# A change to a kernel

A Trainium2 kernel in raw Bass. Each change is traced through the code before it is run; then its result is given, and at the end why.

## The inputs

From the reference program:

~~~python
D_MODEL = 1024
BATCH = 1
SEQ = 256
DEPTH = 1
HEAD_DIM = 64
SCALE = HEAD_DIM ** -0.5
NSA_HEADS = 8
NSA_GROUPS = 2
NSA_HPG = NSA_HEADS // NSA_GROUPS
CMP_LEN = 32
CMP_STRIDE = 16
CMP_HIDDEN = 128
SEL_BLOCK = 64
SEL_TOPN = 8
WINDOW = 256
WIN_QBLOCK = 128
MOBA_HEADS = 4
MOBA_BLOCK = 256
MOBA_TOPK = 3
MEM_LEN = 256
MEM_HEADS = 4
GATHER_QCHUNK = 32
N_BRANCHES = 3
D_FF = -(-8 * D_MODEL // (3 * 256)) * 256
REL_BUCKETS = 32
REL_MAX_DIST = 128
N_BIAS_HEADS = NSA_HEADS + MOBA_HEADS
RMS_EPS = 1e-6
NEG_INF = -1e30
FORCE_SCORE = 1e4
NSA_Q_W = NSA_HEADS * HEAD_DIM
NSA_KV_W = NSA_GROUPS * HEAD_DIM
NSA_GATE_W = NSA_HEADS * 3
MOBA_W = MOBA_HEADS * HEAD_DIM
MEM_W = MEM_HEADS * HEAD_DIM
SPLIT_SIZES = (NSA_Q_W,) + (NSA_KV_W,) * 6 + (NSA_GATE_W,) + (MOBA_W,) * 3 + (MEM_W,) + (D_MODEL,) * N_BRANCHES
IN_WIDTH = sum(SPLIT_SIZES)
kernel_name = 'hybrid_nsa_moba_memory_block'
_drawn_inputs = setup_inputs
def setup_inputs(seed: int = 0) -> dict:
    key = jax.random.key(seed)
    ks = jax.random.split(key, 24)
    def nrm(k, shape, scale):
        return jax.random.normal(k, shape, jnp.float32) * scale
    def gain(k):
        return 1.0 + 0.05 * jax.random.normal(k, (DEPTH, D_MODEL), jnp.float32)
    return {
        'x': nrm(ks[0], (BATCH, SEQ, D_MODEL), 1.0),
        'mem': nrm(ks[1], (BATCH, MEM_LEN, D_MODEL), 1.0),
        'rel_bias': nrm(ks[2], (REL_BUCKETS, N_BIAS_HEADS), 0.1),
        'pre_mix_g': gain(ks[3]),
        'mem_norm_g': gain(ks[4]),
        'post_mix_g': gain(ks[5]),
        'w_in': nrm(ks[6], (DEPTH, D_MODEL, IN_WIDTH), D_MODEL ** -0.5),
        'cmp_pos_k': nrm(ks[7], (DEPTH, CMP_LEN, HEAD_DIM), 0.02),
        'cmp_w1_k': nrm(ks[8], (DEPTH, CMP_LEN * HEAD_DIM, CMP_HIDDEN), (CMP_LEN * HEAD_DIM) ** -0.5),
        'cmp_w2_k': nrm(ks[9], (DEPTH, CMP_HIDDEN, HEAD_DIM), CMP_HIDDEN ** -0.5),
        'cmp_pos_v': nrm(ks[10], (DEPTH, CMP_LEN, HEAD_DIM), 0.02),
        'cmp_w1_v': nrm(ks[11], (DEPTH, CMP_LEN * HEAD_DIM, CMP_HIDDEN), (CMP_LEN * HEAD_DIM) ** -0.5),
        'cmp_w2_v': nrm(ks[12], (DEPTH, CMP_HIDDEN, HEAD_DIM), CMP_HIDDEN ** -0.5),
        'w_mem_kv': nrm(ks[13], (DEPTH, D_MODEL, 2 * MEM_W), D_MODEL ** -0.5),
        'w_nsa_o': nrm(ks[14], (DEPTH, NSA_Q_W, D_MODEL), NSA_Q_W ** -0.5),
        'w_moba_o': nrm(ks[15], (DEPTH, MOBA_W, D_MODEL), MOBA_W ** -0.5),
        'w_mem_o': nrm(ks[16], (DEPTH, MEM_W, D_MODEL), MEM_W ** -0.5),
        'w_mix_out': nrm(ks[17], (DEPTH, D_MODEL, D_MODEL), D_MODEL ** -0.5),
        'pre_ffn_g': gain(ks[18]),
        'post_ffn_g': gain(ks[19]),
        'w_ffn_gate': nrm(ks[20], (DEPTH, D_MODEL, D_FF), D_MODEL ** -0.5),
        'w_ffn_up': nrm(ks[21], (DEPTH, D_MODEL, D_FF), D_MODEL ** -0.5),
        'w_ffn_down': nrm(ks[22], (DEPTH, D_FF, D_MODEL), D_FF ** -0.5),
    }
def setup_inputs(seed=0):
    import zlib
    import numpy as np
    out = dict(_drawn_inputs(seed))
    spreads = {}
    factors = {'mem_norm_g': 2.885, 'cmp_pos_k': 64.0, 'cmp_pos_v': 14.984, 'rel_bias': 3.505}
    for name, (base, spread) in spreads.items():
        noise = np.random.default_rng([zlib.crc32(name.encode()), seed]).standard_normal(out[name].shape)
        drawn = base * np.exp(spread * noise) if base else spread * noise
        out[name] = __import__('jax').numpy.asarray(drawn.astype(out[name].dtype))
    for name, factor in factors.items():
        out[name] = (out[name] * factor).astype(out[name].dtype)
    return out
~~~

## The kernel

This version passes the check below. Parts that the changes do not touch are left out, as marked.

~~~python
from contextlib import ExitStack
import concourse.bass as bass
from concourse import mybir
F32 = mybir.dt.float32
F32R = mybir.dt.float32r
ALU = mybir.AluOpType
ACT = mybir.ActivationFunctionType
AX = mybir.AxisListType.X
P = 128
SEQ = 256
TILES = SEQ // P
D = 1024
KD = D // P
HD = 64
SCALE = HD ** -0.5
NSA_H, GROUPS, HPG = 8, 2, 4
# ... lines 17 to 24 left out
KF = D_FF // P
# ... lines 26 to 28 left out
C_QM, C_KM, C_VM, C_QX, C_GATES = 1304, 1560, 1816, 2072, 2328
ATT_W = C_GATES
SLICE = 512
# ... lines 32 to 42 stand in the diff
G_W, BP_W = 512, 384
def job_plan():
    jobs = []
# ... lines 46 to 59 left out
def build_layer(nc, a, out, g_scratch):
# ... lines 61 to 63 left out
    outf = out[0].rearrange("(t p) d -> p t d", p=P)
    def rows(name):
        return a[name][0].rearrange("(k p) n -> p k n", p=P)
    w_in, w_memkv = rows("w_in"), rows("w_mem_kv")
    w_nsa, w_moba, w_mem, w_mix = rows("w_nsa_o"), rows("w_moba_o"), rows("w_mem_o"), rows("w_mix_out")
    w_gate, w_up, w_down = rows("w_ffn_gate"), rows("w_ffn_up"), rows("w_ffn_down")
    with ExitStack() as ctx:
# ... lines 71 to 74 left out
        def sem(name):
            return ctx.enter_context(nc.semaphore(name))
# ... lines 77 to 79 left out
        xh = sb("xh", [P, KD, SEQ], F32R)
        xl = sb("xl", [P, KD, SEQ], F32R)
        xs = sb("xs", [P, TILES, D])
        const0 = sb("const0", [P, P + TILES])
        ident, row_any = const0[:, 0:P], const0[:, P:P + TILES]
        grows = sb("grows", [3 * KD, P])
        gcol = sb("gcol", [P, 3 * KD])
        gpost = sb("gpost", [P, D])
        eps = sb("eps", [P, 1])
        ssq = sb("ssq", [P, 8, TILES])
        part = sb("part", [P, 2, 2, TILES])
        rstd = sb("rstd", [P, 8, TILES])
        small = sb("small", [P, 64])
# ... lines 93 to 96 left out
        gates = sb("gates", [P, TILES, 3 * D])
        with ExitStack() as s:
            w1 = sb("w1", [P, 2, PAIRS, CMP_HID], F32, s)
        oh = sb("oh", [P, 8, SEQ], F32R)
        ol = sb("ol", [P, 8, SEQ], F32R)
# ... lines 102 to 134 left out
        with late:
            ah = sb("ah", [P, KF, SEQ], F32R, late)
            al = sb("al", [P, KF, SEQ], F32R, late)
            yb = sb("yb", [P, TILES, D], F32, late)
            tmp = sb("tmp", [P, TILES, SLICE], F32, late)
            silu = sb("silu", [P, TILES, GU_W], F32, late)
            act_tok = sb("act_tok", [P, TILES, GU_W], F32, late)
        acc = psum("acc", [P, 2, TILES, 512])
# ... lines 143 to 148 left out
        lo_done = sem("lo_done")
        mm_done = sem("mm_done")
        acc0_done = sem("acc0_done")
        ev = [sem("ev0"), sem("ev1")]
# ... lines 153 to 155 left out
        reld, cmpd, gpostd, g_stored, bp_d, out_d = (sem("reld"), sem("cmpd"), sem("gpostd"), sem("g_stored"),
                                                     sem("bp_d"), sem("out_d"))
        dve_c, act_c = sem("dve_c"), sem("act_c")
        ssq_done = sem("ssq_done")
        root_done = sem("root_done")
        rstd_done = sem("rstd_done")
        tp_done, th_done, tl_done = sem("tp_done"), sem("th_done"), sem("tl_done")
        pre_pe, pre_dve, pre_act = sem("pre_pe"), sem("pre_dve"), sem("pre_act")
        grow_done = sem("grow_done")
        tb_pe, tb_ev = sem("tb_pe"), [sem("tb_ev0"), sem("tb_ev1")]
        qk_pe, qk_ev = sem("qk_pe"), [sem("qk_ev0"), sem("qk_ev1")]
        cmp_g, cmp_pe, cmp_dve, cmp_act = sem("cmp_g"), sem("cmp_pe"), sem("cmp_dve"), sem("cmp_act")
        s_done, x_done, e_done, r_done, p_done = (sem("s_done"), sem("x_done"), sem("e_done"), sem("r_done"),
                                                  sem("p_done"))
        t_done, te_done, pv_done = sem("t_done"), sem("te_done"), sem("pv_done")
# ... lines 171 to 178 stand in the diff
            return ATT_TAIL if v // 4 == B_ATT + 4 else SLICE
        def prob_cols(kind, t):
            if kind == "mem":
# ... lines 182 to 187 left out
        def _(sp):
# ... lines 189 to 196 left out
            def plain(u, src, k0, c0, w=SLICE):
                unit(u, u % RAW, [(raw[:, u % RAW, :, 0:w], src[:, k0:k0 + 4, c0:c0 + w])])
            for c in range(2):
                sp.dma_start(mems[:, :, SLICE * c:SLICE * c + SLICE], memf[:, :, SLICE * c:SLICE * c + SLICE]).then_inc(memd[c], 16)
            sp.dma_start(raw[:, 0, 0:2, :], w_memkv[:, 0:2, 0:SLICE]).then_inc(sub0d, 16)
            sp.dma_start(raw[:, 0, 2:4, :], w_memkv[:, 2:4, 0:SLICE]).then_inc(loaded[0], 32)
            plain(1, w_memkv, 4, 0)
            sp.dma_start(xs[:], xf).then_inc(xd, 16)
            plain(2, w_in, 0, 0)
            plain(3, w_in, 4, 0)
            sp.wait_ge(grow_done, 2)
            sp.dma_start(g_scratch, grow[:]).then_inc(g_stored, 16)
            sp.wait_ge(g_stored, 16)
            sp.dma_start(bp[:], bass.AP(g_scratch.tensor, 0, [[1, P], [G_W, BIAS_H], [1, BP_W]])).then_inc(bp_d, 16)
            u = 4
            for b in range(1, 5):
# ... lines 213 to 223 stand in the diff
            for n in range(2):
                plain(u, w_nsa, 0, SLICE * n)
                u += 1
# ... lines 227 to 230 left out
            def gate_up(i, j):
                for half in range(2):
                    u, slot = U_GU + 2 * i + half, (2 * j + half) % RAW
# ... lines 234 to 240 left out
            for j in range(2 * KF // 4):
                u = U_DOWN + j
                cut = []
                for c in (0, 2):
# ... lines 245 to 254 stand in the diff
            nc.gpsimd.memset(hidv[:], 0.0).then_inc(zeroed, 1)
            nc.gpsimd.memset(vcz[:], 0.0).then_inc(zeroed, 1)
            pool.wait_ge(bp_d, 16)
            for kv, name in enumerate(("cmp_w1_k", "cmp_w1_v")):
# ... lines 259 to 262 left out
            nc.gpsimd.dma_start(gpost[:], bass.AP(a["post_mix_g"].tensor, 0, [[0, P], [1, D]])).then_inc(gpostd, 16)
            pool.wait_ge(cmp_pe, 1)
            nc.gpsimd.memset(pcz[:], 0.0).then_inc(zeroed, 1)
            for n, (kind, *_r) in enumerate(jobs):
                pool.wait_ge(r_done, n + 1)
                for t in range(TILES):
                    lo, hi = prob_cols(kind, t)
# ... lines 270 to 277 stand in the diff
            for i, name in enumerate(("mem_norm_g", "pre_mix_g", "pre_ffn_g")):
                nc.scalar.dma_start(grows[KD * i:KD * i + KD, :], a[name][0].rearrange("(k p) -> k p", p=P)).then_inc(gaind[min(i, 1)], 16)
                if i == 0:
# ... lines 281 to 296 left out
            def hi_to(v_end):
                while split[0] <= min(v_end, 2 * UNITS - 1):
                    v = split[0]
                    u = v // 2
                    hi(v, u % RAW, v % 2, width(v), 32 * (u // RAW + 1))
                    split[0] += 1
            chain = [0]
            def link(ins):
                chain[0] += 1
                ins.then_inc(act_c, 1)
                act.wait_ge(act_c, chain[0])
            def wait_block(b, t, v_last):
                if t == 0:
                    act.wait_ge(acc0_done, b + 1)
                else:
                    act.wait_ge(mm_done, v_last + 1)
            def round_hi(r, j):
# ... lines 314 to 331 stand in the diff
            hi_to(4)
            act.wait_ge(ssq_done, 2)
            roots(0)
            hi_to(5)
            for t in range(TILES):
                nc.scalar.activation(junk[:, 2 + t], xs[:, t], ACT.Square, accum_out=ssq[:, 1, t:t + 1]).then_inc(ssq_done, 1)
# ... lines 338 to 340 left out
            def evac_cols(b):
                v_last = 4 * b + 3
# ... lines 343 to 345 left out
                if b == 0:
                    dst, i, w = kvm[:, 0, :], 0, SLICE
                else:
                    w = ATT_TAIL if b == 5 else SLICE
                    dst, i = pat[:, 0, SLICE * (b - 1):SLICE * (b - 1) + w], 1
                src = acc[:, b % 2, 0, 0:w]
                if b == B_ATT:
                    dst, src = pair_queries(dst, src)
# ... lines 354 to 374 left out
            nc.scalar.activation(hx[:, 2, :], hx[:, 1, :], ACT.Tanh, scale=0.7978845608028654).then_inc(cmp_act, 1)
            evac_cols(4)
            act.wait_ge(ev[0], B_ATT + 3)
            act.wait_ge(ev[1], B_ATT + 3)
            nc.scalar.activation(gsig[:], pat[:, :, C_GN:C_GN + 3 * NSA_H], ACT.Tanh, scale=0.5).then_inc(cmp_act, 1)
            hi_to(24)
            evac_qk(6)
# ... lines 382 to 391 stand in the diff
                act.wait_ge(t_done, t_count(n))
                if n >= 2:
                    act.wait_ge(pv_done, n - 1)
                w = 512 if jobs[n][0] == "mem" else 384
                nc.scalar.activation(pts[:, n % 2, 0:w], ptb[:, 0:w], ACT.Copy).then_inc(te_done, 1)
            def evac_o(n):
                if ends_pair(n):
                    act.wait_ge(pv_done, n + 1)
                    nc.scalar.activation(oh[:, pair_of(n), :], ob[:, 0:256], ACT.Copy).then_inc(oh_done, 1)
            for n in range(JOBS + 2):
                hi_to(V_GATE + n + AHEAD)
                if n < JOBS:
                    kind = jobs[n][0]
                    act.wait_ge(x_done, n + 1)
                    src = sbank if kind == "mem" else sx
                    if n >= 2:
                        act.wait_ge(t_done, t_count(n - 2))
                    for t in range(TILES):
                        lo, hic = prob_cols(kind, t)
                        ins = nc.scalar.activation(sx[:, n % 2, lo:hic], src[:, n % 2, lo:hic], ACT.Exp,
# ... lines 412 to 419 stand in the diff
                if 1 <= n <= JOBS:
                    evac_pt(n - 1)
                if n >= 2:
                    evac_o(n - 2)
            hi_to(V_NSA + 2 + AHEAD)
            for j in range(2):
                round_hi(2, j)
            hi_to(V_MIX + AHEAD)
# ... lines 428 to 448 stand in the diff
            roots(3)
            nc.scalar.preload_act_table(ACT.Silu)
            def ffn_hi(i, j, s):
                v = V_GU + AHEAD + s + 4 * i
                vj = AHEAD + s + 4 * j
                hi(v, (vj // 2) % RAW, vj % 2, SLICE, ((V_GU + vj) // 2 // RAW + 1) * 32 + (i - j) * 16)
            def ffn_ah(i):
                act.wait_ge(at_done, i + 1)
# ... lines 457 to 463 stand in the diff
                    if t == 0:
                        act.wait_ge(acc0_done, i + (B_GU + 1))
                    else:
                        act.wait_ge(mm_done, i * 4 + (V_GU + 4))
# ... lines 468 to 474 stand in the diff
                    ffn_act(it * 2 + (1 + j), 1 - j, False)
            split[0] = V_GU + 4 * GU_BLOCKS + AHEAD
            hi_to(V_DOWN + 2 + AHEAD)
            ffn_ah(GU_BLOCKS - 1)
            nc.scalar.preload_act_table(ACT.Sqrt)
# ... lines 480 to 490 stand in the diff
            def lo(v, slot, half, w):
                dve.wait_ge(hi_done, v + 1)
                k = (2 * slot + half) % SUBS
                nc.vector.tensor_tensor(wl[:, k, :, 0:w], raw[:, slot, 2 * half:2 * half + 2, 0:w],
                                        wh[:, k, :, 0:w].bitcast(F32), ALU.subtract).then_inc(lo_done, 1)
            def lo_to(v_end):
                while split[0] <= min(v_end, 2 * UNITS - 1):
                    v = split[0]
                    lo(v, v // 2 % RAW, v % 2, width(v))
                    split[0] += 1
            chain = [0]
            def link(ins):
                chain[0] += 1
                ins.then_inc(dve_c, 1)
                dve.wait_ge(dve_c, chain[0])
            def wait_block(b, t, v_last):
                if t == 0:
                    dve.wait_ge(acc0_done, b + 1)
                else:
                    dve.wait_ge(mm_done, v_last + 1)
            def round_lo(r, j):
# ... lines 512 to 521 stand in the diff
            nc.vector.memset(eps[:], EPS).then_inc(pre_dve, 1)
            dve.wait_ge(pre_pe, 1)
            nc.vector.tensor_copy(gcol[:, 0:KD], acc[:, 1, 1, 0:KD]).then_inc(pre_dve, 1)
            def reciprocals(i, slot):
                nc.vector.reciprocal(rstd[:, slot, :], small[:, 2 * i:2 * i + 2]).then_inc(rstd_done, 1)
            for j in range(4):
                round_lo(0, j)
                lo_to(j)
                if j == 1:
                    dve.wait_ge(pre_pe, 2)
                    nc.vector.tensor_copy(gcol[:, KD:3 * KD], acc[:, 1, 1, P + KD:P + 3 * KD]).then_inc(pre_dve, 1)
# ... lines 533 to 550 left out
            def evac_cols(b):
                v_last = 4 * b + 3
                lo_to(v_last + AHEAD)
                wait_block(b, 1, v_last)
                if b == 0:
                    dst, i, w = kvm[:, 1, :], 0, SLICE
                else:
                    w = ATT_TAIL if b == 5 else SLICE
                    dst, i = pat[:, 1, SLICE * (b - 1):SLICE * (b - 1) + w], 1
                src = acc[:, b % 2, 1, 0:w]
                if b == B_ATT:
                    dst, src = pair_queries(dst, src)
# ... lines 563 to 586 left out
            for kv in range(2):
                for g in range(GROUPS):
                    for jj in range(2):
                        src = qkt[HD * g:HD * g + HD, QK_KC + kv, jj:jj + 1]
                        pos = post[HD * g:HD * g + HD, kv, jj:jj + 1]
                        ins = nc.vector.tensor_tensor(
# ... lines 593 to 628 left out
            for g, bank in enumerate((ob, ptb)):
                hs = slice(HPG * g, HPG * g + HPG)
                ins = nc.vector.tensor_tensor(xc[:, :, hs, 0:NCMP],
                                              bank[:, 0:P].rearrange("p (t h c) -> p t h c", t=2, h=HPG)[:, :, :, 0:NCMP],
                                              tbc[:, :, hs, 0:NCMP], ALU.add)
            link(ins)
            link(nc.vector.tensor_reduce(cst[:, 0, :], x16, AX, ALU.max))
            m16 = cst[:, 0, :]
            nc.vector.tensor_tensor(x16, x16, bass.AP(m16.tensor, m16.offset, [m16.ap[0], [1, 16], [0, NCMP]]), ALU.subtract).then_inc(cmp_dve, 1)
# ... lines 638 to 657 stand in the diff
                    dve.wait_ge(s_done, n + 1)
                    if kind == "mem":
                        link(nc.vector.tensor_reduce(jst[:, 0, n, :], sbank[:, n % 2].rearrange("p (t k) -> p t k", t=2), AX, ALU.max))
                    else:
                        if n >= 2:
                            dve.wait_ge(t_done, t_count(n - 2))
                        for t in range(TILES):
                            c0, c1 = prob_cols(kind, t)
                            nc.vector.tensor_tensor(sx[:, n % 2, c0:c1], sbank[:, n % 2, c0:c1], tb[:, bh, 128 * (1 - t):256], ALU.add).then_inc(dve_c, 1)
# ... lines 667 to 685 left out
                if n == 0:
# ... lines 687 to 691 left out
                    for t in range(TILES):
                        f8 = cst[:, 3, NSA_H * t:NSA_H * t + NSA_H]
                        ins = nc.vector.scalar_tensor_tensor(
                            pcz[:, t].rearrange("p g i c -> p (g i) c")[:, :, 0:NCMP], xc[:, t, :, 0:NCMP], row_any[:, t:t + 1],
                            bass.AP(f8.tensor, f8.offset, [f8.ap[0], [1, NSA_H], [0, NCMP]]), ALU.mult, ALU.mult)
                    ins.then_inc(cmp_dve, 1)
                if n >= 2 and ends_pair(n - 2):
# ... lines 699 to 707 stand in the diff
            lo_to(V_NSA + 2 + AHEAD)
            for j in range(2):
                round_lo(2, j)
            merge(B_NSA + 1)
# ... lines 712 to 744 stand in the diff
            def ffn_al(i):
                dve.wait_ge(ah_done, i + 1)
                nc.vector.tensor_tensor(al[:, bass.ds(i * 2, 2), :], ptb[:].rearrange("p (k n) -> p k n", k=2),
# ... lines 748 to 754 stand in the diff
                    dve.wait_ge(silu_done, i * 2 + (t + 1))
                    if not first:
                        dve.wait_ge(at_done, i)
                    nc.vector.scalar_tensor_tensor(act_tok[:, t], acc[:, j % 2, t, GU_W:2 * GU_W], rstd[:, 3, t:t + 1],
                                                   silu[:, t], ALU.mult, ALU.mult).then_inc(prod_done, 1)
# ... lines 760 to 762 left out
                    ffn_dve(it * 2 + (1 + j), 1 - j, False)
            split[0] = V_GU + 4 * GU_BLOCKS + AHEAD
# ... lines 765 to 775 stand in the diff
                c = slice(P * t, P * t + P)
                nc.tensor.matmul(bank[:, 0:w], h[:, k, c], wh[:, slot, s, 0:w], start=first, stop=False)
                nc.tensor.matmul(bank[:, 0:w], h[:, k, c], wl[:, slot, s, 0:w], start=False, stop=False)
                return nc.tensor.matmul(bank[:, 0:w], l[:, k, c], wh[:, slot, s, 0:w], start=False, stop=last)
            def sub(v, slot, parity, h, l, k0, w, first, last):
                pe.wait_ge(lo_done, v + 1)
                for t in range(TILES):
                    for s in range(2):
                        ins = product(acc[:, parity, t], h, l, k0 + s, t, slot, s, w,
                                      first and s == 0, last and s == 1)
                    if t == 0 and last:
                        ins.then_inc(acc0_done, 1)
                ins.then_inc(mm_done, 1)
            def free_acc(b, static=True):
                if static and b < 2:
                    return
                for t in range(TILES):
                    pe.wait_ge(ev[t], b - 1)
            def whole_block(b, v0, subs, h, l, k0=0, w=SLICE, ready=None, after=None):
                free_acc(b)
                for i in range(subs):
                    if ready is not None:
                        pe.wait_ge(tl_done, 4 * ready + i + 1)
# ... lines 799 to 806 stand in the diff
                                                  src[:, t, P * (2 * j + kk):P * (2 * j + kk) + P], ident)
                ins.then_inc(tp_done, 1)
# ... lines 809 to 813 left out
            nc.tensor.transpose(acc[:, 1, 1, 0:KD], grows[0:KD, :], ident[0:KD, 0:KD]).then_inc(pre_pe, 1)
# ... lines 815 to 835 left out
            def bias_tables(i):
# ... lines 837 to 839 left out
                for i in (2 * i, 2 * i + 1):
                    if i >= 2:
                        pe.wait_ge(tb_ev[i % 2], i // 2)
                    dst = (ptb, ob)[i % 2]
                    nc.tensor.matmul(dst[:].rearrange("p (a n) -> p a n", a=2), flip, bp[:, 2 * i:2 * i + 2, 0:256],
                                     start=True, stop=True).then_inc(tb_pe, 1)
            def compressed_bias():
                for t in range(TILES):
                    off = 31 + P * (1 - t)
                    src = bp[:, 0:NSA_H, off:off + 1]
# ... lines 850 to 853 left out
            whole_block(B_MEMKV, 0, 4, memh, meml, ready=0,
                        after={0: [gains_and_bias_row], 1: [round_x], 3: [positions]})
# ... lines 856 to 896 left out
            whole_block(2, 8, 4, xh, xl,
                        after={1: [lambda: qk_batch(0, 1, [lambda t: kvm[:, t, 0:P], lambda t: kvm[:, t, P:2 * P]])],
# ... lines 899 to 902 left out
            whole_block(5, 20, 4, xh, xl, w=ATT_TAIL,
                        after={0: [compress_2], 1: [lambda: qk_batch(5, 5, [col(C_QM), col(C_QM + P)])],
                               2: [lambda: qk_batch(6, 5, [col(C_KM), col(C_KM + P)])], 3: [compressed_scores]})
            def scores(n):
                kind, h, qb, qh, kb, _bh = jobs[n]
                half = slice(HD * qh, HD * qh + HD)
# ... lines 909 to 931 left out
            def values(n):
# ... lines 933 to 939 left out
                dst = ob[HD * (h % 2):HD * (h % 2) + HD]
# ... lines 941 to 952 left out
                nc.tensor.matmul(dst[:, 0:256], v[0], pts[:, n % 2, 0:256], start=starts, stop=False)
                c0 = 0 if kind == "mem" else P
                nc.tensor.matmul(dst[:, c0:256], v[1], pts[:, n % 2, 256:512 - c0], start=False, stop=ends).then_inc(pv_done, 1)
# ... lines 956 to 971 stand in the diff
                    pe.wait_ge(cmp_dve, 5)
                    pe.wait_ge(te_done, 1)
                    for g in range(GROUPS):
                        for t in range(TILES):
                            ins = nc.tensor.transpose(ptb[:, 256 * g + P * t:256 * g + P * t + P],
                                                      pcz[:, t, g].rearrange("p i c -> p (i c)"), ident)
                    ins.then_inc(t_done, 1)
                if 1 <= n <= JOBS:
# ... lines 980 to 998 stand in the diff
                else:
                    pe.wait_ge(prod_done, i * 2 - 2)
                for s in range(4):
                    sub(i * 4 + (V_GU + s), s, j, xh, xl, 2 * s, SLICE, s == 0, s == 3)
# ... lines 1003 to 1014 left out
            with nc.tensor.Fori(0, (GU_BLOCKS - 3) // 2) as it:
                for j in range(2):
# ... lines 1017 to 1029 stand in the diff
    exact = BUCKETS // 2
    safe = np.maximum(dist, 1).astype(np.float32)
    logd = np.log(safe / np.float32(exact)).astype(np.float32) / np.float32(np.log(MAX_DIST / exact))
# ... lines 1033 to 1058 left out
~~~

## The check

Each version is built for the chip and then run in the instruction-level simulator with its race detector on. The run must end, and the outputs must be finite and agree with the reference within bounds. A version can fail by a data race, a semaphore race, a deadlock, NaN or inf, wrong values, a read of memory that it has not written, or a refusal by the build. The simulator fills memory that was never written with NaN and refuses most reads of bytes that still belong to an earlier tile.

## Change 1, to the kernel above

~~~diff
--- before.py
+++ after.py
@@ -32,11 +32,11 @@
 ATT_TAIL = ATT_W - 4 * SLICE
 RAW, SUBS = 4, 4
 AHEAD = SUBS - 1
-B_MEMKV, B_ATT, B_GATE, B_MOBA, B_MEM, B_NSA, B_MIX, B_GU, B_DOWN = 0, 1, 6, 12, 14, 16, 18, 20, 31
+B_MEMKV, B_ATT, B_GATE, B_MOBA, B_GATE_MEM, B_MEM, B_NSA, B_MIX, B_GU, B_DOWN = 0, 1, 6, 10, 12, 14, 16, 18, 20, 31
 GU_BLOCKS, GU_W = 11, 256
 U_GU, U_DOWN = 32, 54
 UNITS = U_DOWN + 2 * KF // 4
-V_GATE, V_MOBA, V_MEM, V_NSA, V_MIX, V_GU, V_DOWN = 24, 48, 50, 52, 56, 2 * U_GU, 2 * U_DOWN
+V_GATE, V_MOBA, V_GATE_MEM, V_MEM, V_NSA, V_MIX, V_GU, V_DOWN = 24, 40, 42, 50, 52, 56, 2 * U_GU, 2 * U_DOWN
 JOBS = 24
 BLK = KD * 256
 QK_MK, QK_Q, QK_KC, QK_VC, QK_KS, QK_KW, QK_QM, QK_KM, QK_QX = 0, 2, 6, 7, 8, 9, 10, 12, 14
@@ -171,8 +171,9 @@
         oh_done, ol_done = sem("oh_done"), sem("ol_done")
         silu_done, prod_done, at_done, ah_done, al_done = (sem("silu_done"), sem("prod_done"), sem("at_done"),
                                                            sem("ah_done"), sem("al_done"))
-        y_done, x1_done, fin_done = sem("y_done"), sem("x1_done"), sem("fin_done")
-        sq_done, sum_done = sem("sq_done"), sem("sum_done")
+        y_done, m_done = sem("y_done"), sem("m_done")
+        x1_done, fin_done = [sem("x1_done0"), sem("x1_done1")], [sem("fin_done0"), sem("fin_done1")]
+        sq_done, sum_done, scaled = sem("sq_done"), sem("sum_done"), sem("scaled")
         junk = qkt[:].rearrange("p (j a) n -> p j (a n)", j=4)
         block = ctx.enter_context(nc.Block())
         def width(v):
@@ -213,11 +214,11 @@
                 for half in range(2):
                     plain(u, w_in, 4 * half, SLICE * b, SLICE if b < 4 else ATT_TAIL)
                     u += 1
-            for b in range(6):
-                for half in range(2):
-                    plain(u, w_in, 4 * half, C_GATES + SLICE * b)
-                    u += 1
-            for w in (w_moba, w_mem):
+            for gate_blocks, w in (((0, 1, 2, 3), w_moba), ((4, 5), w_mem)):
+                for b in gate_blocks:
+                    for half in range(2):
+                        plain(u, w_in, 4 * half, C_GATES + SLICE * b)
+                        u += 1
                 unit(u, u % RAW, [(raw[:, u % RAW, 2 * n:2 * n + 2, :], w[:, :, SLICE * n:SLICE * n + SLICE])
                                   for n in range(2)])
                 u += 1
@@ -245,10 +246,11 @@
                     n, k = divmod(4 * j + c, KF)
                     cut.append((raw[:, u % RAW, c:c + 2, :], w_down[:, k:k + 2, SLICE * n:SLICE * n + SLICE]))
                 unit(u, u % RAW, cut)
-            for i in range(4):
-                t, c = i % 2, SLICE * (i // 2)
-                sp.wait_ge(fin_done, i + 1)
-                sp.dma_start(outf[:, t, c:c + SLICE], xs[:, t, c:c + SLICE]).then_inc(out_d, 16)
+            for t in range(TILES):
+                for n in range(2):
+                    c = slice(SLICE * n, SLICE * n + SLICE)
+                    sp.wait_ge(fin_done[n], t + 1)
+                    sp.dma_start(outf[:, t, c], xs[:, t, c]).then_inc(out_d, 16)
             sp.wait_ge(out_d, 16 * 4)
         @block.gpsimd
         def _(pool):
@@ -270,8 +272,24 @@
                     ins = nc.gpsimd.tensor_scalar(sx[:, n % 2, lo:hi], sx[:, n % 2, lo:hi], jst[:, 4, n, t:t + 1], 1.0,
                                                   ALU.mult, ALU.mult)
                 ins.then_inc(p_done, 1)
-            pool.wait_ge(x1_done, 4)
+            for n in range(2):
+                for t in range(TILES):
+                    pool.wait_ge(ev[t], B_MEM + n + 1)
+                    c = slice(SLICE * n, SLICE * n + SLICE)
+                    moba, mem = gates[:, t, D:2 * D], gates[:, t, 2 * D:3 * D]
+                    nc.gpsimd.tensor_tensor(moba[:, c], moba[:, c], mem[:, c], ALU.add).then_inc(m_done, 1)
+            def residual(t, slot, rstd_count, ev_count, signal):
+                y = yb[:, t, SLICE:D]
+                pool.wait_ge(ev[t], ev_count)
+                pool.wait_ge(rstd_done, rstd_count)
+                nc.gpsimd.tensor_scalar(y, y, rstd[:, slot, t:t + 1], 1.0, ALU.mult, ALU.mult).then_inc(scaled, 1)
+                pool.wait_ge(scaled, t + (1 if signal is x1_done else 3))
+                nc.gpsimd.tensor_tensor(xs[:, t, SLICE:D], xs[:, t, SLICE:D], y, ALU.add).then_inc(signal[1], 1)
+            for t in range(TILES):
+                residual(t, 2, 3 + t, B_MIX + 2, x1_done)
             nc.gpsimd.dma_start(gpost[:], bass.AP(a["post_ffn_g"].tensor, 0, [[0, P], [1, D]])).then_inc(gpostd, 16)
+            for t in range(TILES):
+                residual(t, 5, 6 + t, B_MIX + 4, fin_done)
         @block.scalar
         def _(act):
             nc.scalar.dma_start(const0[:], a["const0"]).then_inc(constd, 16)
@@ -314,18 +332,26 @@
                 act.wait_ge(tp_done, 4 * r + j + 1)
                 bank = quad[j]
                 dst = memh if r == 0 else xh
+                if r == 3:
+                    t, k0 = j // 2, 4 * (j % 2)
+                    for kk in range(4):
+                        g = 2 * KD + k0 + kk
+                        ins = nc.scalar.activation(dst[:, k0 + kk, P * t:P * t + P], bank[:, P * kk:P * kk + P], ACT.Copy,
+                                                   scale=gcol[:, g:g + 1])
+                    ins.then_inc(th_done, 1)
+                    return
                 for kk in range(2):
                     k = 2 * j + kk
-                    g = {0: k, 1: KD + k, 3: 2 * KD + k}.get(r)
-                    scale = 0.5 if r == 2 else gcol[:, g:g + 1]
+                    scale = 0.5 if r == 2 else gcol[:, KD * r + k:KD * r + k + 1]
                     ins = nc.scalar.activation(dst[:, k, :], bank[:, 256 * kk:256 * kk + 256], ACT.Copy, scale=scale)
                 ins.then_inc(th_done, 1)
             act.wait_ge(pre_dve, 2)
             for j in range(4):
                 round_hi(0, j)
                 hi_to(j)
-            def roots(i):
-                nc.scalar.activation(small[:, 2 * i:2 * i + 2], ssq[:, i, :], ACT.Sqrt, bias=eps[:], scale=1.0 / D).then_inc(root_done, 1)
+            def roots(i, t0=0, t1=TILES):
+                nc.scalar.activation(small[:, 2 * i + t0:2 * i + t1], ssq[:, i, t0:t1], ACT.Sqrt, bias=eps[:],
+                                     scale=1.0 / D).then_inc(root_done, 1)
             act.wait_ge(pre_dve, 3)
             for j in range(4):
                 round_hi(1, j)
@@ -382,10 +408,11 @@
             evac_cols(5)
             act.wait_ge(cmp_dve, 4)
             nc.scalar.activation(xc[:, :, :, 0:NCMP], xc[:, :, :, 0:NCMP], ACT.Exp, scale=SCALE).then_inc(cmp_act, 1)
-            def evac_gate(b):
-                for t in range(TILES):
-                    wait_block(b, t, 4 * b + 3)
-                    c = SLICE * (b - B_GATE)
+            def evac_gate(b, v_last):
+                for t in range(TILES):
+                    act.wait_ge(ev[t], b)
+                    wait_block(b, t, v_last)
+                    c = SLICE * (b - B_GATE) if b < B_MOBA else SLICE * (b - B_GATE_MEM + 4)
                     nc.scalar.activation(gates[:, t, c:c + SLICE], acc[:, b % 2, t], ACT.Tanh,
                                          scale=rstd[:, 4, t:t + 1]).then_inc(ev[t], 1)
             def evac_pt(n):
@@ -412,8 +439,10 @@
                                                    bias=jst[:, 1, n, t:t + 1], scale=SCALE,
                                                    accum_out=jst[:, 2, n, t:t + 1])
                     ins.then_inc(e_done, 1)
-                    if n % 4 == 3:
-                        evac_gate(B_GATE + n // 4)
+                if n < 16 and n % 4 == 3:
+                    evac_gate(B_GATE + n // 4, V_GATE + n)
+                if n in (21, 25):
+                    evac_gate(B_GATE_MEM + (n - 21) // 4, V_GATE + n)
                 if n == 2:
                     act.wait_ge(t_done, 2)
                     nc.scalar.activation(pct[:], ptb[:], ACT.Copy).then_inc(te_done, 1)
@@ -428,21 +457,31 @@
             for j in range(2, 4):
                 round_hi(2, j)
             nc.scalar.preload_act_table(ACT.Sqrt)
-            def squares(i, n, b, v_last):
-                for t in range(TILES):
-                    wait_block(b, t, v_last)
-                    nc.scalar.activation(tmp[:, t], acc[:, b % 2, t], ACT.Square, accum_out=part[:, i, n, t:t + 1]).then_inc(sq_done, 1)
+            def squares(i, n, t, b, v_last):
+                wait_block(b, t, v_last)
+                if n:
+                    act.wait_ge(sq_done, 4 * i + 2)
+                nc.scalar.activation(tmp[:, t], acc[:, b % 2, t], ACT.Square, accum_out=part[:, i, n, t:t + 1]).then_inc(sq_done, 1)
+            hi_to(V_MIX + 3 + AHEAD)
+            for t in range(TILES):
+                squares(0, 0, t, B_MIX, V_MIX + 3)
+            hi_to(V_MIX + 7)
+            squares(0, 1, 0, B_MIX + 1, V_MIX + 7)
+            act.wait_ge(sum_done, 1)
+            roots(2, 0, 1)
+            hi_to(V_GU + 1)
+            round_hi(3, 0)
+            squares(0, 1, 1, B_MIX + 1, V_MIX + 7)
+            round_hi(3, 1)
+            hi_to(V_GU + 2)
+            act.wait_ge(sum_done, 2)
+            roots(2, 1, 2)
+            hi_to(V_GU + 3)
+            for j in (2, 3):
+                round_hi(3, j)
+            hi_to(V_GU + AHEAD + 3)
             for n in range(2):
-                v_last = V_MIX + 4 * n + 3
-                hi_to(v_last + AHEAD)
-                if n:
-                    act.wait_ge(sq_done, 2)
-                squares(0, n, B_MIX + n, v_last)
-            act.wait_ge(sum_done, 1)
-            roots(2)
-            for j in range(4):
-                round_hi(3, j)
-            act.wait_ge(x1_done, 4)
+                act.wait_ge(x1_done[n], 2)
             for t in range(TILES):
                 nc.scalar.activation(yb[:, t], xs[:, t], ACT.Square, accum_out=ssq[:, 3, t:t + 1]).then_inc(ssq_done, 1)
             act.wait_ge(ssq_done, 6)
@@ -457,7 +496,8 @@
                 nc.scalar.activation(ah[:, bass.ds(i * 2, 2), :], ptb[:], ACT.Copy).then_inc(ah_done, 1)
             def ffn_act(i, j, first):
                 for s in range(4):
-                    ffn_hi(i, j, s)
+                    if not first:
+                        ffn_hi(i, j, s)
                     if s == 2 and not first:
                         ffn_ah(i - 1)
                 for t in range(TILES):
@@ -468,7 +508,7 @@
                     if not first:
                         act.wait_ge(prod_done, i * 2 + (t - 1))
                     nc.scalar.activation(silu[:, t], acc[:, j % 2, t, 0:GU_W], ACT.Silu, scale=rstd[:, 3, t:t + 1]).then_inc(silu_done, 1)
-            act.wait_ge(rstd_done, 4)
+            act.wait_ge(rstd_done, 5)
             ffn_act(0, 0, True)
             with nc.scalar.Fori(0, (GU_BLOCKS - 1) // 2) as it:
                 for j in range(2):
@@ -480,11 +520,11 @@
             for n in range(2):
                 v_last = V_DOWN + 11 * n + 10
                 hi_to(v_last + AHEAD)
-                if n:
-                    act.wait_ge(sq_done, 6)
-                squares(1, n, B_DOWN + n, v_last)
-            act.wait_ge(sum_done, 2)
-            roots(4)
+                for t in range(TILES):
+                    squares(1, n, t, B_DOWN + n, v_last)
+                    if n:
+                        act.wait_ge(sum_done, 3 + t)
+                        roots(4, t, t + 1)
         @block.vector
         def _(dve):
             split = [0]
@@ -512,10 +552,18 @@
                 dve.wait_ge(th_done, 4 * r + j + 1)
                 bank = quad[j]
                 h, l = (memh, meml) if r == 0 else (xh, xl)
+                if r == 3:
+                    t, k0 = j // 2, 4 * (j % 2)
+                    for kk in range(4):
+                        k = k0 + kk
+                        ins = nc.vector.scalar_tensor_tensor(l[:, k, P * t:P * t + P], bank[:, P * kk:P * kk + P],
+                                                             gcol[:, 2 * KD + k:2 * KD + k + 1],
+                                                             h[:, k, P * t:P * t + P].bitcast(F32), ALU.mult, ALU.subtract)
+                    ins.then_inc(tl_done, 1)
+                    return
                 for kk in range(2):
                     k = 2 * j + kk
-                    g = {0: k, 1: KD + k, 3: 2 * KD + k}.get(r)
-                    scale = 0.5 if r == 2 else gcol[:, g:g + 1]
+                    scale = 0.5 if r == 2 else gcol[:, KD * r + k:KD * r + k + 1]
                     ins = nc.vector.scalar_tensor_tensor(l[:, k, :], bank[:, 256 * kk:256 * kk + 256], scale,
                                                          h[:, k, :].bitcast(F32), ALU.mult, ALU.subtract)
                 ins.then_inc(tl_done, 1)
@@ -638,20 +686,18 @@
             def merge(b):
                 c = SLICE * (b % 2)
                 branch = {B_MOBA: 1, B_MEM: 2, B_NSA: 0}[b - b % 2]
-                v_last = V_MOBA + b - B_MOBA if b < B_NSA else V_NSA + 2 * (b - B_NSA) + 1
+                v_last = {B_MOBA: V_MOBA, B_MEM: V_MEM}[b - b % 2] + b % 2 if b < B_NSA else V_NSA + 2 * (b - B_NSA) + 1
                 lo_to(v_last + AHEAD)
                 for t in range(TILES):
+                    if b >= B_MEM:
+                        dve.wait_ge(ev[t], b)
                     wait_block(b, t, v_last)
                     g = gates[:, t, D * branch + c:D * branch + c + SLICE]
-                    dst = yb[:, t, c:c + SLICE] if b < B_MEM else tmp[:, t]
-                    nc.vector.scalar_tensor_tensor(dst, g, 1.0, acc[:, b % 2, t], ALU.add, ALU.mult).then_inc(ev[t], 1)
-                    if b >= B_MEM:
+                    nc.vector.scalar_tensor_tensor(g, g, 1.0, acc[:, b % 2, t], ALU.add, ALU.mult).then_inc(ev[t], 1)
+                    if b >= B_NSA:
                         dve.wait_ge(ev[t], b + 1)
-                        ins = nc.vector.tensor_tensor(yb[:, t, c:c + SLICE], yb[:, t, c:c + SLICE], tmp[:, t], ALU.add)
-                        if b >= B_NSA:
-                            ins.then_inc(y_done, 1)
-                        else:
-                            link(ins)
+                        dve.wait_ge(m_done, 2 * (b - B_NSA) + t + 1)
+                        nc.vector.tensor_tensor(yb[:, t, c:c + SLICE], g, gates[:, t, D + c:D + c + SLICE], ALU.add).then_inc(y_done, 1)
             for n in range(JOBS + 2):
                 if n < JOBS:
                     kind, h, _qb, _qh, _kb, bh = jobs[n]
@@ -699,9 +745,8 @@
                     p = pair_of(n - 2)
                     dve.wait_ge(oh_done, p + 1)
                     nc.vector.tensor_tensor(ol[:, p, :], ob[:, 0:256], oh[:, p, :].bitcast(F32), ALU.subtract).then_inc(ol_done, 1)
-                if n == JOBS:
-                    merge(B_MOBA)
-                    merge(B_MOBA + 1)
+                if n in (17, 18):
+                    merge(B_MOBA + n - 17)
             merge(B_MEM)
             merge(B_MEM + 1)
             merge(B_NSA)
@@ -712,33 +757,44 @@
             lo_to(V_MIX + AHEAD)
             for j in range(2, 4):
                 round_lo(2, j)
-            def gain_halves(i, b0, v_last):
-                for n in range(2):
-                    lo_to(v_last[n] + AHEAD)
-                    for t in range(TILES):
-                        dve.wait_ge(sq_done, 4 * i + 2 * n + t + 1)
-                        nc.vector.tensor_tensor(yb[:, t, SLICE * n:SLICE * n + SLICE], acc[:, (b0 + n) % 2, t],
-                                                gpost[:, SLICE * n:SLICE * n + SLICE], ALU.mult).then_inc(ev[t], 1)
-                nc.vector.tensor_tensor(ssq[:, 2 * i + 2, :], part[:, i, 0, :], part[:, i, 1, :], ALU.add).then_inc(sum_done, 1)
-            def residual(slot, signal):
-                for n in range(2):
-                    for t in range(TILES):
-                        c = slice(SLICE * n, SLICE * n + SLICE)
-                        dve.wait_ge(ev[t], ev_base[slot] + n + 1)
-                        nc.vector.scalar_tensor_tensor(xs[:, t, c], yb[:, t, c], rstd[:, slot, t:t + 1], xs[:, t, c],
-                                                       ALU.mult, ALU.add).then_inc(signal, 1)
-            ev_base = {2: B_MIX, 5: B_MIX + 2}
+            def gain(i, n, t, b0):
+                dve.wait_ge(sq_done, 4 * i + 2 * n + t + 1)
+                nc.vector.tensor_tensor(yb[:, t, SLICE * n:SLICE * n + SLICE], acc[:, (b0 + n) % 2, t],
+                                        gpost[:, SLICE * n:SLICE * n + SLICE], ALU.mult).then_inc(ev[t], 1)
+            def sum_halves(i, t):
+                nc.vector.tensor_tensor(ssq[:, 2 * i + 2, t:t + 1], part[:, i, 0, t:t + 1], part[:, i, 1, t:t + 1],
+                                        ALU.add).then_inc(sum_done, 1)
+            def finish(i, t, root_count, slot, signal):
+                dve.wait_ge(root_done, root_count)
+                c = 2 * (2 * i + 2) + t
+                nc.vector.reciprocal(rstd[:, slot, t:t + 1], small[:, c:c + 1]).then_inc(rstd_done, 1)
+                dve.wait_ge(rstd_done, root_count)
+                dve.wait_ge(ev[t], B_MIX + 1 + 2 * i)
+                nc.vector.scalar_tensor_tensor(xs[:, t, 0:SLICE], yb[:, t, 0:SLICE], rstd[:, slot, t:t + 1], xs[:, t, 0:SLICE],
+                                               ALU.mult, ALU.add).then_inc(signal[0], 1)
             dve.wait_ge(gpostd, 16)
-            gain_halves(0, B_MIX, [V_MIX + 3, V_MIX + 7])
-            dve.wait_ge(root_done, 3)
-            reciprocals(2, 2)
-            dve.wait_ge(rstd_done, 3)
-            residual(2, x1_done)
-            for j in range(4):
+            lo_to(V_MIX + 3 + AHEAD)
+            for t in range(TILES):
+                gain(0, 0, t, B_MIX)
+            lo_to(V_MIX + 7)
+            gain(0, 1, 0, B_MIX)
+            sum_halves(0, 0)
+            lo_to(V_GU)
+            finish(0, 0, 3, 2, x1_done)
+            lo_to(V_GU + 1)
+            round_lo(3, 0)
+            round_lo(3, 1)
+            gain(0, 1, 1, B_MIX)
+            sum_halves(0, 1)
+            lo_to(V_GU + 2)
+            finish(0, 1, 4, 2, x1_done)
+            lo_to(V_GU + 3)
+            for j in (2, 3):
                 round_lo(3, j)
-            dve.wait_ge(root_done, 4)
+            lo_to(V_GU + AHEAD + 3)
+            dve.wait_ge(root_done, 5)
             reciprocals(3, 3)
-            dve.wait_ge(rstd_done, 4)
+            dve.wait_ge(rstd_done, 5)
             def ffn_lo(i, j, s):
                 vj = AHEAD + s + 4 * j
                 lo(V_GU + AHEAD + s + 4 * i, (vj // 2) % RAW, vj % 2, SLICE)
@@ -748,7 +804,8 @@
                                         ah[:, bass.ds(i * 2, 2), :].bitcast(F32), ALU.subtract).then_inc(al_done, 1)
             def ffn_dve(i, j, first):
                 for s in range(4):
-                    ffn_lo(i, j, s)
+                    if not first:
+                        ffn_lo(i, j, s)
                     if s == 2 and not first:
                         ffn_al(i - 1)
                 for t in range(TILES):
@@ -765,11 +822,14 @@
             lo_to(V_DOWN + 2 + AHEAD)
             ffn_al(GU_BLOCKS - 1)
             dve.wait_ge(gpostd, 32)
-            gain_halves(1, B_DOWN, [V_DOWN + 10, V_DOWN + 21])
-            dve.wait_ge(root_done, 5)
-            reciprocals(4, 5)
-            dve.wait_ge(rstd_done, 5)
-            residual(5, fin_done)
+            lo_to(V_DOWN + 10 + AHEAD)
+            for t in range(TILES):
+                gain(1, 0, t, B_DOWN)
+            lo_to(V_DOWN + 21)
+            for t in range(TILES):
+                gain(1, 1, t, B_DOWN)
+                sum_halves(1, t)
+                finish(1, t, 6 + t, 5, fin_done)
         @block.tensor
         def _(pe):
             def product(bank, h, l, k, t, slot, s, w, first, last):
@@ -799,8 +859,31 @@
                     sub(v0 + i, (v0 + i) % SUBS, b % 2, h, l, k0 + 2 * i, w, i == 0, i == subs - 1)
                     for work in (after or {}).get(i, ()):
                         work()
+            def by_tiles(b, v0, subs, h, l, k0, ready=None, after=None, first=True):
+                for t in range(TILES):
+                    for i in range(subs):
+                        v = v0 + i
+                        if t == 0:
+                            pe.wait_ge(lo_done, v + 1)
+                        if ready is not None and i % 2 == 0:
+                            pe.wait_ge(tl_done, ready + 2 * t + i // 2 + 1)
+                        for s in range(2):
+                            ins = product(acc[:, b % 2, t], h, l, k0 + 2 * i + s, t, v % SUBS, s, SLICE,
+                                          first and i == 0 and s == 0, i == subs - 1 and s == 1)
+                        if t == 1:
+                            ins.then_inc(mm_done, 1)
+                        elif i == subs - 1:
+                            ins.then_inc(acc0_done, 1)
+                        for work in (after or {}).get((t, i), ()):
+                            work()
             def transpose_bank(r, j, src):
                 bank = quad[j]
+                if r == 3:
+                    t, k0 = j // 2, 4 * (j % 2)
+                    for kk in range(4):
+                        ins = nc.tensor.transpose(bank[:, P * kk:P * kk + P], src[:, t, P * (k0 + kk):P * (k0 + kk) + P], ident)
+                    ins.then_inc(tp_done, 1)
+                    return
                 for kk in range(2):
                     for t in range(TILES):
                         ins = nc.tensor.transpose(bank[:, 256 * kk + P * t:256 * kk + P * t + P],
@@ -956,16 +1039,15 @@
             for n in range(JOBS + 2):
                 if n < JOBS:
                     scores(n)
-                if n < JOBS:
-                    if n % 4 == 0:
-                        free_acc(B_GATE + n // 4)
-                    sub(V_GATE + n, n % SUBS, (n // 4) % 2, xh, xl, 2 * (n % 4), SLICE, n % 4 == 0, n % 4 == 3)
-                elif n == JOBS:
-                    whole_block(B_MOBA, V_MOBA, 1, oh, ol, 0)
-                    whole_block(B_MOBA + 1, V_MOBA + 1, 1, oh, ol, 0)
+                if n in (16, 17):
+                    pe.wait_ge(ol_done, 2)
+                    whole_block(B_MOBA + n - 16, V_GATE + n, 1, oh, ol, 0)
                 else:
-                    for i in range(2):
-                        whole_block(B_MEM + i, V_MEM + i, 1, oh, ol, 2)
+                    b, i = divmod(n, 4) if n < 16 else divmod(n - 18, 4)
+                    b += B_GATE if n < 16 else B_GATE_MEM
+                    if i == 0:
+                        free_acc(b)
+                    sub(V_GATE + n, n % SUBS, b % 2, xh, xl, 2 * i, SLICE, i == 0, i == 3)
                 if n == 0:
                     qk_batch(7, 6, [col(C_QX), col(C_QX + P)])
                 if n == 2:
@@ -980,19 +1062,33 @@
                     turn(n - 1)
                 if n >= 2:
                     values(n - 2)
-            def rounds(r, first, src, ready, count):
+            def merged_banks(first, count):
+                pe.wait_ge(y_done, count)
                 for j in (first, first + 1):
-                    pe.wait_ge(ready, count)
-                    if r == 3:
-                        pe.wait_ge(tl_done, 8 + j + 1)
-                    transpose_bank(r, j, src)
-            pe.wait_ge(ol_done, 8)
-            whole_block(B_NSA, V_NSA, 2, oh, ol, 4)
-            whole_block(B_NSA + 1, V_NSA + 2, 2, oh, ol, 4, after={0: [lambda: rounds(2, 0, yb, y_done, 2)]})
-            whole_block(B_MIX, V_MIX, 4, xh, xl, ready=2, after={0: [lambda: rounds(2, 2, yb, y_done, 4)]})
-            whole_block(B_MIX + 1, V_MIX + 4, 4, xh, xl)
-            rounds(3, 0, xs, x1_done, 2)
-            whole_block(B_GU, V_GU, 4, xh, xl, ready=3, after={1: [lambda: rounds(3, 2, xs, x1_done, 4)]})
+                    transpose_bank(2, j, yb)
+            def new_x_banks(t):
+                for n in range(2):
+                    pe.wait_ge(x1_done[n], t + 1)
+                for j in (2 * t, 2 * t + 1):
+                    pe.wait_ge(tl_done, 8 + j + 1)
+                    transpose_bank(3, j, xs)
+            pe.wait_ge(ol_done, 4)
+            for i in range(2):
+                whole_block(B_MEM + i, V_MEM + i, 1, oh, ol, 2)
+            for n in range(2):
+                v, b = V_NSA + 2 * n, B_NSA + n
+                free_acc(b)
+                sub(v, v % SUBS, b % 2, oh, ol, 4, SLICE, True, False)
+                if n == 0:
+                    pe.wait_ge(ol_done, 8)
+                else:
+                    merged_banks(0, 2)
+                sub(v + 1, (v + 1) % SUBS, b % 2, oh, ol, 6, SLICE, False, True)
+            whole_block(B_MIX, V_MIX, 4, xh, xl, ready=2, after={0: [lambda: merged_banks(2, 4)]})
+            free_acc(B_MIX + 1)
+            by_tiles(B_MIX + 1, V_MIX + 4, 4, xh, xl, 0, after={(1, 2): [lambda: new_x_banks(0)]})
+            free_acc(B_GU)
+            by_tiles(B_GU, V_GU, 4, xh, xl, 0, ready=12, after={(0, 2): [lambda: new_x_banks(1)]})
             def ffn_body(i, j, first):
                 if first:
                     free_acc(B_GU + 1)
@@ -1017,13 +1113,14 @@
                     ffn_body(it * 2 + (3 + j), 1 - j, False)
             for n in range(2):
                 pe.wait_ge(prod_done, 2 * (GU_BLOCKS - 1 + n))
-                for i in range(11):
+                for i in range(11 if n == 0 else 8):
                     v = V_DOWN + 11 * n + i
                     sub(v, v % SUBS, (B_DOWN + n) % 2, ah, al, 2 * i, SLICE, i == 0, i == 10)
                     if n == 0 and i == 1:
                         ffn_turn_at(GU_BLOCKS)
                     if n == 0 and i == 8:
                         pe.wait_ge(al_done, GU_BLOCKS)
+            by_tiles(B_DOWN + 1, V_DOWN + 19, 3, ah, al, 16, first=False)
 def bucket_onehot():
     import numpy as np
     dist = 255 - np.arange(G_W)
~~~

### Trace

1. Hunks in order.
- Constants: `B_MOBA` 10, `B_GATE_MEM` 12, `V_MOBA` 40, `V_GATE_MEM` 42; the block order changes.
- Semaphores: `m_done` and `scaled` are new; `x1_done` and `fin_done` become pairs.
- SP: load order of gates, `w_moba` and `w_mem`; output waits.
- Pool: adds on `gates`; `residual` on `yb`/`xs` columns 512 to 1023.
- ACT: `round_hi` for r == 3 goes by token tile; `roots` by column; `evac_gate` moved; `squares` by tile; first `ffn_hi` dropped.
- DVE: the same for `round_lo`; `merge` in place on `gates`; `gain`/`sum_halves`/`finish`; first `ffn_lo` dropped.
- PE: job loop order, `by_tiles`, `merged_banks`, `new_x_banks`, split last down block.

2. Units against sub numbers. Units 0 to 11 give v = 0..23. Gate blocks 0..3 take units 12..19 (v 24..39), `w_moba` unit 20 (40, 41), gates 4 and 5 units 21..24 (42..49), `w_mem` unit 25 (50, 51), NSA from 52. PE uses `V_GATE + n` for n = 0..25, so 24..49: n = 16, 17 give 40, 41 for blocks 10, 11; n = 18 gives b = 12; n = 25 gives b = 13, i = 3. ACT evacuates block 12 at n = 21 (v_last 45) and 13 at n = 25 (v_last 49). All agree. Columns: block 12 gives `SLICE * 4` = 2048, the mem gate that `merge(14)` reads; blocks 8 and 9 give 1024 and 1536, read by merges 10 and 11.

3. Counts on `ev[t]`. Each block up to the second mix block (19) adds one, so block b brings it to b + 1. ACT evacuates gates and DVE merges, so two engines increment it. `evac_gate` has `act.wait_ge(ev[t], b)`, putting block 12 after merge 11. Merges from 14 on wait for `ev[t]` of b. Merge 10 has no such wait: can it increment before `evac_gate(9)`, so that `free_acc(11)` (`ev` 10) passes on the wrong increment? `merge(10)` stands at DVE n = 17, after `dve.wait_ge(s_done, 18)` for job 17. `evac_gate(9)` is issued by ACT at n = 15, before `evac_pt(14)`, whose activation increments `te_done`. PE multiplies `pts` in `values(14)` at n = 16, before `scores(17)`; the wait on `te_done` in `values` is in left-out lines. A further order is printed: DVE at n = 17, before the merge, waits `oh_done` if a pair ends with job 15, and ACT issues that `evac_o(15)` after the gate. The pair ends are also in left-out lines. The printed structure puts the gate before the merge, with a small remainder resting on unseen lines.

4. Moba operands. Block 10 starts at n = 16 after `ol_done` 2. `oh_done, p + 1` means pairs end in index order, and moba uses indices 0 and 1 (k0 = 0), thus the earliest jobs. Is there a cycle? PE n = 18 waits `ev` 11, from DVE n = 17; that DVE trip needs `mm_done` 41 (PE n = 16) and at most `values(15)` (PE n = 17). PE n = 22 needs `ev` 12 from DVE n = 18. No cycle.

5. Gate merge data. Pool waits `ev[t]` of 15, then 16, which merges 14 and 15 provide; moba halves were written before. It increments `m_done` in the order (0,0), (0,1), (1,0), (1,1); DVE waits `2 * (b - B_NSA) + t + 1`, or 1..4. The merge updates g in place, waits `ev[t]` of b + 1, and then adds. `yb` gets its first write later than before. Both Pool operands are SBUF, so the PSUM ban does not apply.

6. Sub lookahead after the loop. ACT's `hi_to(57)` needs a slot freed by v 53; PE runs 50, 51, 52, waits `ol_done` 8 (given in the DVE loop before the merges), then 53. DVE's `merge(14)` converts to 53 and `merge(16)` to 56. `merged_banks(0, 2)` follows v 54 and waits both y tiles of block 16. No cycle.

7. `by_tiles` on the second mix block, v 60..63. Tile 0 runs all four subs without `mm_done`; four slots hold exactly 60..63, and conversion of 63 needs only sub 59. Tile 0 ends with `acc0_done` 20; ACT squares, DVE gains (`sq_done` 3), `sum_done` 1, `roots(2, 0, 1)`, `root_done` 3. DVE first does `lo_to(64)`, which needs sub 60 of tile 1, a sub PE can run at once. `finish(0, 0)` and Pool's `residual(0)` then give both `x1_done` 1, which PE awaits after (1, 2). Before that ACT's `hi_to(65)` needs sub 61, also earlier. It closes.

8. Does `round_hi(3, 0)` overwrite `xh` while sub 63 of tile 1 reads it? It writes `P * t` columns with t = 0; remaining mix products read columns 128 to 255. Tile 0 products precede the transpose on PE, and the Trainium skill's TensorE page says matmuls complete in program order, so `tp_done` covers them. Banks j = 2, 3 write tile 1 only after transposes issued in the following block. Each bank waits for `tl_done` 9..12, the prior round's last reader.

9. Block 20. `ready=12` gives waits 13, 14 for tile 0 and 15, 16 for tile 1; subs 0, 1 use k 0..3, which is bank j = 0 (or 2). After (0, 2) PE wants `x1_done` 2. DVE reaches `finish(0, 1)` through `gain(0, 1, 1)` (`sq_done` 4, from mix sub 63) and `lo_to(66)`, needing sub 62 only. ACT's `squares(0, 1, 1)` sits between the two `round_hi` calls and waits `mm_done` 64, which PE reaches without `tl_done` 14. Afterwards both sides go to V_GU + 6, exactly the four dropped `ffn_hi`/`ffn_lo` subs; the next is i = 1, V_GU + 7.

10. Counters. `rstd_done`: 2, then 3, 4, then 5, then 6, 7; Pool waits 3 + t and 6 + t. `root_done` has the same numbers. `scaled` waits are 1, 2, 3, 4. `sum_done` is 1..4 with ACT waiting 3 + t. `ev` is 19 and 20 after mix, 21 and 22 after down: `finish` waits 19 and 21, Pool 20 and 22. `small` column `2 * (2 * i + 2) + t` matches `roots(2)` and `roots(4)`.

11. Buffer reuse. ACT's square into `yb` waits both `x1_done` 2, after Pool and DVE have read it. The `gpost` reload follows `ev` 20 for both tiles, past every first-round gain. `tmp` reuse waits `sq_done` 2 and 6; the second round's first squares follow `sum_done` 2, which DVE gives after `sq_done` 4.

12. Down block 32: eight subs with last false, then `by_tiles` at v 127, k0 = 16, three subs ending at 129 = 2 * 65 - 1. `first=False` keeps accumulating. Tile 0 and tile 1 occupy different banks, so ACT and DVE reads of tile 0 do not meet PE. The output DMAs wait `fin_done[n]` t + 1, written by one engine each.

13. Weighing. The riskiest new accesses are `round_hi(3, 0)` writing `xh` inside the mix block, closed by the `P * t` column split, and the unguarded `ev` increment of merge 10, closed by the job chain through `s_done` as far as the lines show. No fault was found; the forecast is that it passes.

Verdict before the run: it passes the check (chance of passing: 82 in 100).

### Result

The version passed the check.

## Why change 1 passed

A near version was refused by the build:

~~~text
ValueError: I-334: Engine Pool is invalid for TensorScalarPtr instruction. Must be DVE. A scalar_tensor_tensor runs only on the Vector engine (DVE), and the compiler refuses the program. Use nc.vector.scalar_tensor_tensor
  line 1149, in kernel: build_layer(nc, a, out, g_scratch)
  line 261, in build_layer: @block.gpsimd
  line 288, in _: residual(nc.gpsimd, pool.wait_ge, 1, t, 2, 3 + t, B_MIX + 2, x1_done)
  line 259, in residual: engine.scalar_tensor_tensor(xs[:, t, c], yb[:, t, c], rstd[:, slot, t:t + 1], xs[:, t, c],
~~~

From that version to this one:

~~~diff
--- before.py
+++ after.py
@@ -174,5 +174,5 @@
         y_done, m_done = sem("y_done"), sem("m_done")
         x1_done, fin_done = [sem("x1_done0"), sem("x1_done1")], [sem("fin_done0"), sem("fin_done1")]
-        sq_done, sum_done = sem("sq_done"), sem("sum_done")
+        sq_done, sum_done, scaled = sem("sq_done"), sem("sum_done"), sem("scaled")
         junk = qkt[:].rearrange("p (j a) n -> p j (a n)", j=4)
         block = ctx.enter_context(nc.Block())
@@ -253,10 +253,4 @@
                     sp.dma_start(outf[:, t, c], xs[:, t, c]).then_inc(out_d, 16)
             sp.wait_ge(out_d, 16 * 4)
-        def residual(engine, wait_ge, n, t, slot, r_count, ev_count, signal):
-            c = slice(SLICE * n, SLICE * n + SLICE)
-            wait_ge(rstd_done, r_count)
-            wait_ge(ev[t], ev_count)
-            engine.scalar_tensor_tensor(xs[:, t, c], yb[:, t, c], rstd[:, slot, t:t + 1], xs[:, t, c],
-                                        ALU.mult, ALU.add).then_inc(signal[n], 1)
         @block.gpsimd
         def _(pool):
@@ -285,9 +279,16 @@
                     moba, mem = gates[:, t, D:2 * D], gates[:, t, 2 * D:3 * D]
                     nc.gpsimd.tensor_tensor(moba[:, c], moba[:, c], mem[:, c], ALU.add).then_inc(m_done, 1)
+            def residual(t, slot, rstd_count, ev_count, signal):
+                y = yb[:, t, SLICE:D]
+                pool.wait_ge(ev[t], ev_count)
+                pool.wait_ge(rstd_done, rstd_count)
+                nc.gpsimd.tensor_scalar(y, y, rstd[:, slot, t:t + 1], 1.0, ALU.mult, ALU.mult).then_inc(scaled, 1)
+                pool.wait_ge(scaled, t + (1 if signal is x1_done else 3))
+                nc.gpsimd.tensor_tensor(xs[:, t, SLICE:D], xs[:, t, SLICE:D], y, ALU.add).then_inc(signal[1], 1)
             for t in range(TILES):
-                residual(nc.gpsimd, pool.wait_ge, 1, t, 2, 3 + t, B_MIX + 2, x1_done)
+                residual(t, 2, 3 + t, B_MIX + 2, x1_done)
             nc.gpsimd.dma_start(gpost[:], bass.AP(a["post_ffn_g"].tensor, 0, [[0, P], [1, D]])).then_inc(gpostd, 16)
             for t in range(TILES):
-                residual(nc.gpsimd, pool.wait_ge, 1, t, 5, 6 + t, B_MIX + 4, fin_done)
+                residual(t, 5, 6 + t, B_MIX + 4, fin_done)
         @block.scalar
         def _(act):
@@ -768,5 +769,8 @@
                 c = 2 * (2 * i + 2) + t
                 nc.vector.reciprocal(rstd[:, slot, t:t + 1], small[:, c:c + 1]).then_inc(rstd_done, 1)
-                residual(nc.vector, dve.wait_ge, 0, t, slot, root_count, B_MIX + 1 + 2 * i, signal)
+                dve.wait_ge(rstd_done, root_count)
+                dve.wait_ge(ev[t], B_MIX + 1 + 2 * i)
+                nc.vector.scalar_tensor_tensor(xs[:, t, 0:SLICE], yb[:, t, 0:SLICE], rstd[:, slot, t:t + 1], xs[:, t, 0:SLICE],
+                                               ALU.mult, ALU.add).then_inc(signal[0], 1)
             dve.wait_ge(gpostd, 16)
             lo_to(V_MIX + 3 + AHEAD)
~~~

The second half of the residual moves to Pool, and that is where the build could most easily refuse it. The near version issued `engine.scalar_tensor_tensor(xs[:, t, c], yb[:, t, c], rstd[:, slot, t:t + 1], xs[:, t, c],` with `nc.gpsimd`; the message says that such an instruction "runs only on the Vector engine (DVE)". That rule comes from the message.

This version does the scale with `nc.gpsimd.tensor_scalar(y, y, rstd[:, slot, t:t + 1], 1.0, ALU.mult, ALU.mult)` and the add with `nc.gpsimd.tensor_tensor`. The Pool job loop of the starting kernel already issues the same form of `tensor_scalar`, with a per-partition scalar from `jst`. DVE keeps its fused form for columns 0 to 511.

The split makes the add read what the scale wrote. `pool.wait_ge(scaled, t + (1 if signal is x1_done else 3))` orders them with counts 1, 2, 3, 4, one increment per scale. All operands are SBUF, so Pool's lack of PSUM access is not met.

The reordering holds as well: ACT and DVE both increment `ev[t]`, and `act.wait_ge(ev[t], b)` together with `dve.wait_ge(ev[t], b)` from block 14 on keeps those blocks in order. Merge 10 has no such wait; its place after block 9 rests on the job chain, part of which is in left-out lines.

On a chip. No chip run of this version is shown, and a pass in the simulator leaves that open.

The trace in hindsight. The forecast was right. Steps 2, 3 and 7 to 10 carry it: block order, `ev` counts, tile split and counters. The build's real risk, whether Pool may run the new instructions, got one line in step 5, on the SBUF operands of the gate adds; step 10 checked the `scaled` counts, but no step asked whether Pool accepts `tensor_scalar`. Step 3 rested on left-out lines for merge 10's missing wait on `ev`, and step 4 on the unseen pair order; the pass settles both for the simulator only.

To carry over. When a fused operation moves to Pool, check that the builder accepts that instruction there; when it is split in two, check that the second waits on the first's completion with a count that matches every use.
